# A change to a kernel

A Trainium2 kernel in raw Bass. Each change is traced through the code before it is run; then its result is given, and at the end why.

## The inputs

From the reference program:

~~~python
D_MODEL = 1024
BATCH = 1
SEQ = 256
DEPTH = 2
GRID_W = 64
CTX_LEN = 256
ROPE_BASE = 10000.0
LN_EPS = 1e-5
DEEPNORM_ALPHA = (2 * DEPTH) ** 0.25
DEEPNORM_BETA = (8 * DEPTH) ** -0.25
N_EVEN = (DEPTH + 1) // 2
N_ODD = DEPTH // 2
H_A = 4
DK_A = D_MODEL // 8
DV_A = D_MODEL // 8
CHUNK_A = 128
RET_EXP_FWD = 5.0
RET_EXP_BWD = 5.5
H_B = 4
DK_B = D_MODEL // 16
DV_B = D_MODEL // 8
GLA_RANK = 16
GLA_TAU = 16.0
CHUNK_B = 64
AB_SPLITS = (H_A * DK_A, H_A * DK_A, H_A * DV_A, H_A * DV_A,
             H_B * DK_B, H_B * DK_B, H_B * DV_B, H_B * DV_B, GLA_RANK, GLA_RANK)
AB_IN = sum(AB_SPLITS)
AB_OUT = H_A * DV_A + H_B * DV_B
H_C = 8
DH_C = D_MODEL // 16
DV_C = 2 * DH_C
Q_BLOCK = 128
C_SPLITS = (H_C * 2 * DH_C, H_C * 2 * DH_C, H_C * DV_C)
C_IN = sum(C_SPLITS)
C_OUT = H_C * DV_C
LAMBDA_STD = 0.1
N_GROUPS = 4
EXPERTS_PER_GROUP = 8
N_EXPERTS = N_GROUPS * EXPERTS_PER_GROUP
TOP_K_EXPERT = 2
D_EXPERT = D_MODEL // 2
MOE_BLOCK = 128
N_ODD_2 = DEPTH // 2
def setup_inputs(seed=0):
    out = dict(first_inputs(seed))
    for name, value in second_inputs(seed + 1).items():
        if name != "x":
            out[name + "_2"] = value
    return out
def setup_inputs(seed=0):
    import zlib
    import numpy as np
    out = dict(_drawn_inputs(seed))
    spreads = {}
    factors = {'ada_b': 7.418,
     'ln1_b': 3.44,
     'ln2_b': 3.356,
     'ab_w_lr_f': 7.678,
     'ab_b_lr_f': 24.279,
     'ab_w_lr_b': 6.684,
     'ab_b_lr_b': 8.0,
     'ab_gn_a': 8.0,
     'ab_gn_b': 8.0,
     'c_lq1': 7.359,
     'c_lk1': 6.981,
     'c_lq2': 8.0,
     'c_lk2': 6.637,
     'c_subln_g': 8.0,
     'moe_b_grp': 8.0,
     'moe_b_rexp': 8.0,
     'ctx_2': 4.907,
     'a_q_ln_g_2': 8.0,
     'a_kv_ln_g_2': 8.0,
     'a_w_uq_2': 2.962,
     'a_w_uk_2': 3.304,
     'a_q_norm_g_2': 8.0,
     'a_k_norm_g_2': 8.0,
     'b_conf_dw_b_2': 8.0,
     'b_conf_ln_g_2': 42.873,
     'b_conf_ln_b_2': 119.047,
     'norm2_g_2': 5.653}
    for name, (base, spread) in spreads.items():
        noise = np.random.default_rng([zlib.crc32(name.encode()), seed]).standard_normal(out[name].shape)
        drawn = base * np.exp(spread * noise) if base else spread * noise
        out[name] = jnp.asarray(drawn.astype(out[name].dtype))
    for name, factor in factors.items():
        out[name] = (out[name] * factor).astype(out[name].dtype)
    return out
~~~

## The kernel

This version passes the check below. Parts that the changes do not touch are left out, as marked.

~~~python
from contextlib import ExitStack
import math
import numpy as np
import concourse.bass as bass
from concourse import mybir
from concourse.alu_op_type import AluOpType as ALU
F32 = mybir.dt.float32
BF16 = mybir.dt.bfloat16
I32 = mybir.dt.int32
U32 = mybir.dt.uint32
ACT = mybir.ActivationFunctionType
# ... lines 12 to 17 stand in the diff
R = 6
SLOT = 2048
# ... lines 20 to 25 left out
NE = NG * EPG
# ... lines 27 to 79 left out
class Count:
    def __init__(self, sem):
        self.sem, self.base, self.total = sem, 0, 0
    def up(self, times=1):
        self.total += times
        return self.sem
    def at(self, k):
        return self.base + k
def dims(ap, *free):
# ... lines 89 to 101 stand in the diff
        def count(name):
            c = Count(ctx.enter_context(nc.semaphore(name)))
            self.counts.append(c)
            return c
        self.bank = [ctx.enter_context(nc.psum_tensor(f"bank{i}", [P, 512], F32)) for i in range(8)]
        self.ring = sb("ring", R * SLOT)
        self.xres = sb("xres", 4 * D)
        self.mod = sb("mod", 6 * D)
        self.actT = sb("actT", KT * T)
        self.misc = sb("misc", 5 * P)
        self.scx = sb("scx", KT * P)
        self.cols = sb("cols", 64)
        self.stat = sb("stat", 512)
        self.pw = sb("pw", 64)
        self.arena = sb("arena", ARENA)
        self.ident = self.misc[:, 0:P]
        self.before = self.misc[:, P:2 * P]
        self.ones = self.misc[:, 2 * P:3 * P]
# ... lines 120 to 126 stand in the diff
        self.dve_done = count("dve_done")
        self.pool_done = count("pool_done")
        self.params_in = count("params_in")
        self.dve_chain = count("dve_chain")
        self.act_chain = count("act_chain")
        self.pool_chain = count("pool_chain")
# ... lines 133 to 144 stand in the diff
        return self.nc.Block(no_gpsimd_drain=True)
    def linker(self, eng, chain):
        def link(ins):
            ins.then_inc(chain.up(), 1)
            eng.wait_ge(chain.sem, chain.total)
        return link
    def plan(self, src, k, n):
        self.W.append((src, k, n))
    def plan_linear(self, w, n0, n1, width=512, ks=4):
        kt = w.shape[0] // P
        for c in range(n0, n1, width):
            e = min(c + width, n1)
# ... lines 157 to 191 stand in the diff
        with self.stage() as block:
            @block.tensor
            def _(pe):
                g0 = 0
                for ci, (ns, tiles, ncols) in enumerate(chunks):
                    kts = sum(self.W[self.used + j][1] for j in range(ns))
                    kt = 0
                    for j in range(ns):
                        self.arrived(pe, self.used)
                        sl, kk = self.slot(self.used), self.W[self.used][1]
                        for n, m in enumerate(tiles):
                            bank = groups[g0 + n][2]
                            earlier = [q for q in range(g0) if groups[q][2] == bank]
                            if j == 0 and earlier:
                                pe.wait_ge(*out_of(earlier[-1]))
# ... lines 207 to 213 left out
                        else:
                            mm.then_inc(self.weights_used.up(), 1)
                            self.frees(self.used, self.weights_used)
                        kt += kk
                        self.used += 1
# ... lines 219 to 229 stand in the diff
                    if on_act:
                        act.wait_ge(self.pe_done.sem, self.pe_done.at(g + 1))
                        nc.scalar.activation(dest(ci, m), self.bank[bank][:, 0:chunks[ci][2]],
# ... lines 233 to 248 stand in the diff
        groups = [(t, g, 4 if 4 * g + 4 <= nb else nb - 4 * g) for t in range(nt) for g in range(G)]
        assert len(groups) <= 8
        with self.stage() as block:
# ... lines 252 to 255 left out
            @block.vector
# ... lines 257 to 262 stand in the diff
                    dst, bank = taken(dve, n)
                    nc.vector.tensor_scalar(dst, bank, scale, None, ALU.mult)
            @block.scalar
            def _(act):
                for n in range(0, len(groups), 2):
                    dst, bank = taken(act, n)
                    nc.scalar.activation(dst, bank, ACT.Copy, scale=scale)
# ... lines 270 to 317 left out
    def st_add_norm(self, y, nt, i_gate, g_row, b_row, buf, finish=None):
        nc = self.nc
        with self.stage() as block:
            @block.gpsimd
            def _(pool):
                self.load_params(pool, [(buf[:, 0:D], rows_to_all(g_row, D)), (buf[:, D:2 * D], rows_to_all(b_row, D))])
                self.rstd(pool, nt, self.dve_done.at(1))
# ... lines 325 to 330 stand in the diff
                for t in range(nt):
# ... lines 332 to 340 left out
                dve.wait_ge(self.params_in.sem, self.params_in.at(32))
                for t in range(nt):
                    ins = nc.vector.tensor_tensor(self.x_tile(t), self.x_tile(t), buf[:, 0:D], ALU.mult)
# ... lines 344 to 387 stand in the diff
# ... lines 388 to 395 left out
    def mixer_ab(self):
        nc, I = self.nc, self.I
        O, VA, G, QKB, VB, LRT, QBT, XX = 0, 4096, 6144, 10240, 12288, 14336, 14848, 16896
# ... lines 399 to 403 left out
        def dest(c, t):
# ... lines 405 to 412 stand in the diff
            def _(pool):
                self.load_params(pool, [(A(rope_at, 512).rearrange("p (t n) -> p t n", t=2),
                                         I["k_rope_a"].rearrange("(t p) n -> p t n", p=P))])
            @block.tensor
            def _(pe):
                self.arrived(pe, self.used)
                sl = self.slot(self.used)
# ... lines 420 to 425 left out
                for t in range(4):
                    for q in range(4):
                        mm = nc.tensor.transpose(self.bank[1 + t][:, q * P:(q + 1) * P],
                                                 A(QKB + t * 512 + q * P, P), self.ident)
# ... lines 430 to 436 stand in the diff
                nc.scalar.activation(self.arena[0:32, LRT:LRT + 512], self.bank[0][0:32, :], ACT.Copy)
# ... lines 438 to 441 left out
            def _(dve):
                link = self.linker(dve, self.dve_chain)
                dve.wait_ge(self.params_in.sem, self.params_in.at(16))
# ... lines 445 to 452 left out
            def _(pool):
                self.load_params(pool, [(A(TAB[2 * i], 2048), I["k_ret"][:, 2048 * i:2048 * (i + 1)]) for i in range(2)])
# ... lines 455 to 496 left out
            def _(act):
                for h in range(4):
                    act.wait_ge(self.sem["mix_done"].sem, self.sem["mix_done"].at(h + 1))
                    nc.scalar.activation(dims(A(O + h * P, 1), [D, 4], [1, P]), self.bank[6 + h % 2][:, :],
                                         ACT.Copy).then_inc(self.act_done.up(), 1)
        LA, GT = XX, XX + 2048
        QD, KD, KTT, KTOK = XX + 3200, XX + 4224, XX + 5248, XX + 6272
# ... lines 504 to 514 left out
            def _(pe):
                pe.wait_ge(self.params_in.sem, self.params_in.at(80))
                for t in range(4):
                    nc.tensor.matmul(self.bank[t][:, :], self.arena[0:32, LRT + t * P:LRT + (t + 1) * P],
                                     wlr(slice(0, 32), 0, 512), start=True, stop=True).then_inc(self.pe_done.up(), 1)
# ... lines 520 to 532 left out
            def _(act):
                act.wait_ge(self.dve_done.sem, self.dve_done.at(1))
                nc.scalar.activation(self.actT[:, 0:2048], self.actT[:, 0:2048], ACT.Exp, scale=-1.0).then_inc(self.act_done.up(), 1)
                act.wait_ge(self.act_done.sem, self.act_done.at(1))
                nc.scalar.activation(self.actT[:, 0:2048], self.actT[:, 0:2048], ACT.Ln, bias=1.0).then_inc(self.act_done.up(), 1)
# ... lines 538 to 544 left out
            def _(pool):
                self.load_params(pool, [(A(GN, 512), rows_to_all(I["ab_gn_a"][0], 512)), (A(GN + 512, 512), rows_to_all(I["ab_gn_b"][0], 512))])
                self.rstd(pool, 32, self.dve_done.at(1))
            @block.scalar
            def _(act):
                nc.scalar.activation(A(XX + 1024, 4096), A(G, 4096), ACT.Silu).then_inc(self.act_done.up(), 1)
# ... lines 551 to 575 left out
    def gla_pair(self, pair, at):
        nc, A = self.nc, self.A
        QT, KTb = at["QBT"] + pair * T, at["QBT"] + 2 * T + pair * T
        LA, GT, QD, KD, KTT, KTOK = at["LA"], at["GT"], at["QD"], at["KD"], at["KTT"], at["KTOK"]
        actT = self.actT
# ... lines 581 to 689 left out
    def plan_experts(self, layer):
        for p in range(NE // 2):
            for src, k, n in self.pair_sources(layer, p):
                self.plan(src, k, n)
# ... lines 694 to 707 left out
        nc, I, A, misc = self.nc, self.I, self.A, self.misc
# ... lines 709 to 824 left out
    def experts(self, layer, nt, part):
        nc, A, bank, sm = self.nc, self.A, self.bank, self.sem
        YS, Q, PW, PK, XS, SG, HH, HT, RS, WT = MOE_BUFFERS
        Y = 0
        PAIRS = NE // 2
# ... lines 830 to 846 left out
        with self.stage() as block:
# ... lines 848 to 856 left out
            def _(pe):
                pe.wait_ge(sm["pick_ready"].sem, sm["pick_ready"].at(1))
                gather_pair().then_inc(sm["gather_done"].up(), 1)
            @block.scalar
            def _(act):
                act.wait_ge(sm["gather_done"].sem, sm["gather_done"].at(1))
                take_tokens().then_inc(sm["xs_ready"].up(), 1)
        with self.stage() as block:
# ... lines 865 to 875 left out
# ... lines 876 to 890 stand in the diff
# ... lines 891 to 893 left out
                last = self.pair_sources(layer, PAIRS - 1)
# ... lines 895 to 909 stand in the diff
# ... lines 910 to 981 left out
            def _(pe):
                for n in range(2 * nt):
                    nc.tensor.matmul(bank[n][:, :], A(Q + n // 2 * P, P), A(YS + n % 2 * 512, 512),
                                     start=True, stop=True).then_inc(self.pe_done.up(), 1)
            @block.vector
            def _(dve):
                for n in range(2 * nt):
                    dve.wait_ge(self.pe_done.sem, self.pe_done.at(n + 1))
                    y = A(Y + n * 512, 512)
                    nc.vector.tensor_tensor(y, y, bank[n][:, :], ALU.add)
# ... lines 992 to 1016 left out
        nc, A, bank = self.nc, self.A, self.bank
# ... lines 1018 to 1127 left out
    def st_attention(self, n, ncomp, operands, value, scale, dv, out_at, P0, lam=None):
        nc, A, sm, bank = self.nc, self.A, self.sem, self.bank
# ... lines 1130 to 1230 left out
    def st_unmix(self, buf):
        nc = self.nc
        with self.stage() as block:
            @block.gpsimd
# ... lines 1235 to 1240 stand in the diff
                nc.vector.tensor_copy(self.xres[:, 0:2 * D], buf)
    def mixer_c(self):
        nc, I, A = self.nc, self.I, self.A
        QR, K, V, QT, KTT, O, XX = 0, 2048, 6144, 10240, 12288, 16384, 18432
        self.st_transpose(lambda t: A(t * D, D), 4, self.put_mixed, self.modulated(lambda t: A(t * D, D), 0))
        self.st_unmix(A(0, 2048))
# ... lines 1247 to 1254 stand in the diff
            @block.gpsimd
            def _(pool):
# ... lines 1257 to 1262 stand in the diff
                dve.wait_ge(self.params_in.sem, self.params_in.at(80))
# ... lines 1264 to 1273 left out
                dve.wait_ge(self.act_done.sem, self.act_done.at(1))
                nc.vector.scalar_tensor_tensor(A(LAM, 8), A(LAM, 8), LAM_INIT, A(LAM + 8, 8), ALU.add, ALU.subtract)
            @block.scalar
            def _(act):
                act.wait_ge(self.dve_done.sem, self.dve_done.at(1))
                nc.scalar.activation(A(LAM, 16), A(LAM, 16), ACT.Exp).then_inc(self.act_done.up(), 1)
# ... lines 1280 to 1290 left out
            def _(pool):
                self.load_params(pool, [(A(GN, D), rows_to_all(I["c_subln_g"][0], D))])
                self.rstd(pool, 16, self.dve_done.at(1))
# ... lines 1294 to 1307 left out
    def st_rms_mod(self, src, z, nt, g_row, i_shift, G):
        nc, A = self.nc, self.A
        with self.stage() as block:
            @block.gpsimd
            def _(pool):
                self.load_params(pool, [(A(G, D), rows_to_all(g_row, D))])
                self.rstd(pool, nt, self.dve_done.at(1))
            @block.vector
            def _(dve):
                link = self.linker(dve, self.dve_chain)
# ... lines 1318 to 1323 stand in the diff
                for t in range(nt):
# ... lines 1325 to 1328 left out
    def st_add(self, y, nt, i_gate):
        nc = self.nc
        with self.stage() as block:
# ... lines 1332 to 1337 stand in the diff
                for t in range(nt):
                    nc.vector.tensor_tensor(self.x_tile(t), self.x_tile(t), y(t), ALU.add)
    def st_group_rms(self, rows, G, g_row, width, more=None):
        nc, A = self.nc, self.A
        n = len(rows)
        with self.stage() as block:
            @block.gpsimd
            def _(pool):
                self.load_params(pool, [(A(G, width), rows_to_all(g_row, width))])
                self.rstd(pool, n, self.dve_done.at(1))
            @block.vector
            def _(dve):
                link = self.linker(dve, self.dve_chain)
                self.moments(link, lambda i: [rows[i]], n, RMS_EPS, False).then_inc(self.dve_done.up(), 1)
                dve.wait_ge(self.params_in.sem, self.params_in.at(16))
# ... lines 1353 to 1355 left out
    def mixer_mla(self):
        nc, I, A = self.nc, self.I, self.A
        CQ, KV, UF, CQT, CKT, QM, KM, VM = 0, 768, 1920, 2944, 3712, 4736, 6272, 9344
        QT, KTT, FT, O, XX = 11392, 13440, 17536, 19584, 20608
        Z = 0
        with self.stage() as block:
            @block.gpsimd
            def _(pool):
                self.load_params(pool, [(self.arena[0:64, Z + t * D:Z + (t + 1) * D],
# ... lines 1365 to 1370 stand in the diff
        self.st_linear(lambda m, k: self.actT[:, k * T + m * P:k * T + m * P + P],
# ... lines 1372 to 1377 left out
        self.st_linear(lambda m, k: A(CQT + k * SEQ + m * P, P), [(1, [0, 1], 384)] * 2, lambda c, t: A(QM + 768 * t + 384 * c, 384))
# ... lines 1379 to 1384 stand in the diff
                    nc.vector.tensor_copy(dims(A(KM + 768 * t, 1), [96, 8], [1, 64]), dims(A(XX + 512 * t, 1), [64, 8], [1, 64]))
                    nc.vector.tensor_copy(dims(A(KM + 768 * t + 64, 1), [96, 8], [1, 32]), dims(A(KV + 288 * t + 256, 1), [0, 8], [1, 32]))
# ... lines 1387 to 1391 left out
            def _(pool):
                self.load_params(pool, [(A(XX, 128).rearrange("p (t n) -> p t n", t=2), I["k_rope_m"].rearrange("(t p) n -> p t n", p=P)),
                                        (A(DT, 1024), I["k_dft_tok"]), (A(DC, 256), I["k_dft_ch"])])
# ... lines 1395 to 1435 left out
        I, H = self.I, 256
# ... lines 1437 to 1443 left out
    def ffn(self, l):
        nc, I, A, bank, sm = self.nc, self.I, self.A, self.bank, self.sem
# ... lines 1446 to 1451 left out
        with self.stage() as block:
            @block.tensor
            def _(pe):
# ... lines 1455 to 1482 left out
                for j in range(n):
                    if j + 1 < n:
                        gateup(j + 1)
# ... lines 1486 to 1492 stand in the diff
# ... lines 1493 to 1495 left out
                    nc.scalar.activation(A(SG + 512 * (j % 2), 512), bank[2 * (j % 2)][:, :], ACT.Silu).then_inc(silu_done.up(), 1)
            @block.vector
            def _(dve):
                link = self.linker(dve, self.dve_chain)
                for j in range(n):
# ... lines 1501 to 1503 left out
# ... lines 1504 to 1509 stand in the diff
                nc.vector.tensor_tensor(self.xres[:, 0:2 * D], self.xres[:, 0:2 * D], A(TMP, 2048), ALU.add)
    def mixer_conv(self):
        nc, I, A, bank, actT = self.nc, self.I, self.A, self.bank, self.actT
# ... lines 1513 to 1517 left out
        rows = [("b_conf_dw_2", 31), ("b_sc_dw_2", 3), ("b_conf_dw_b_2", 1), ("b_conf_ln_g_2", 1), ("b_conf_ln_b_2", 1)]
        with self.stage() as block:
            @block.tensor
            def _(pe):
# ... lines 1522 to 1535 left out
                pe.wait_ge(self.params_in.sem, self.params_in.at(80))
                for c in range(4):
                    mm = nc.tensor.transpose(bank[6][:, 64 * c:64 * c + 37], self.arena[0:37, RW + c * P:RW + (c + 1) * P], self.ident[0:37, 0:37])
# ... lines 1539 to 1545 stand in the diff
                for name, k in rows:
                    src = I[name][0] if k > 1 else I[name]
# ... lines 1548 to 1551 left out
            def _(act):
                for j in range(0, 10, 2):
                    act.wait_ge(self.pe_done.sem, self.pe_done.at(j + 1))
                    nc.scalar.activation(A(U + 512 * j, 512), bank[j % 6][:, :], ACT.Sigmoid if j == 2 else ACT.Copy).then_inc(self.act_done.up(), 1)
# ... lines 1556 to 1565 left out
        with self.stage() as block:
# ... lines 1567 to 1611 left out
            def _(act):
                act.wait_ge(self.dve_done.sem, self.dve_done.at(3))
                nc.scalar.activation(A(CV, 1024), A(CV, 1024), ACT.Sqrt).then_inc(self.act_done.up(), 1)
# ... lines 1615 to 1619 left out
# ... lines 1620 to 1636 stand in the diff
        self.plan_linear(I["a_w_uq_2"][0].rearrange("r h d -> r (h d)"), 0, 768, width=384)
        self.plan_linear(I["a_w_uk_2"][0].rearrange("r h d -> r (h d)"), 0, 512)
# ... lines 1639 to 1683 stand in the diff
# ... lines 1684 to 1686 left out
    I = {n: nc.dram_tensor(n, a.shape, mybir.dt.from_np(a.dtype), kind="ExternalInput").ap() for n, a in arrays.items()}
# ... lines 1688 to 1691 left out
~~~

## The check

Each version is built for the chip and then run in the instruction-level simulator with its race detector on. The run must end, and the outputs must be finite and agree with the reference within bounds. A version can fail by a data race, a semaphore race, a deadlock, NaN or inf, wrong values, a read of memory that it has not written, or a refusal by the build. The simulator fills memory that was never written with NaN and refuses most reads of bytes that still belong to an earlier tile.

## Change 1, to the kernel above

~~~diff
--- before.py
+++ after.py
@@ -12,6 +12,10 @@
 AX_X = mybir.AxisListType.X
 P = 128
 D = 1024
+AB_CHUNKS = [[0, 1, 2, 3]] * 7
+AB_ROUNDS = [(0, 1), (0, 2), (1, 0), (1, 1), (1, 2), (2, 0), (2, 1)]
+C_CHUNKS = [[0, 1]] * 2 + [[0, 1, 2, 3]] * 4
+C_ROUNDS = [(2, 2), (3, 0), (3, 1), (3, 2)]
 KT = D // P
 SEQ = 256
 T = 2 * SEQ
@@ -89,13 +93,13 @@
     return bass.AP(tensor=ap.tensor, offset=ap.offset, ap=[list(ap.ap[0])] + [list(f) for f in free])
 def rows_to_all(ap_row, n):
     return bass.AP(tensor=ap_row.tensor, offset=ap_row.offset, ap=[[0, P], [1, n]])
-def build_program(nc, I, out, debug=None):
+def build_program(nc, I, out):
     ctx = ExitStack()
     with ctx:
-        Program(nc, ctx, I, out, debug).run()
+        Program(nc, ctx, I, out).run()
 class Program:
-    def __init__(self, nc, ctx, I, out, debug):
-        self.nc, self.I, self.out, self.debug = nc, I, out, debug
+    def __init__(self, nc, ctx, I, out):
+        self.nc, self.I, self.out = nc, I, out
         def sb(name, n, dt=F32, p=P):
             return ctx.enter_context(nc.sbuf_tensor(name, [p, n], dt))
         self.counts = []
@@ -120,7 +124,6 @@
         self.iota = self.misc[:, 3 * P:4 * P]
         self.mean_of = self.misc[:, 4 * P:5 * P]
         self.loaded = [ctx.enter_context(nc.semaphore(f"loaded{i}")) for i in range(R)]
-        self.freed = {}
         self.weights_used = count("weights_used")
         self.pe_done = count("pe_done")
         self.act_done = count("act_done")
@@ -133,12 +136,17 @@
         self.sem = {n: count(n) for n in (
             "silu_done", "h_ready", "gather_done", "xs_ready", "pick_ready",
             "weigh_ready", "turned", "turn_out", "ys_ready", "sum_done", "added", "exp_done", "max_done",
+            "vec_in", "bias_in", "x_in", "mods_in", "ada_bias", "ada_done", "ada_added", "ada_stored",
             "score_done", "h_turned", "hT_ready", "pieces_used", "gateup_done", "down_done", "mix_done", "aT_ready", "o_out", "o_done", "stored", "ov_loaded")}
         self.ov = [([ctx.enter_context(nc.semaphore(f"ov{l}_weights{j}")) for j in range(6)],
                     *(ctx.enter_context(nc.semaphore(f"ov{l}_{n}")) for n in ("pe", "act", "dve", "slots_free"))) for l in range(2)]
         self.W = []
         self.sent = 0
         self.used = 0
+        self.place = []
+        self.slot_loads = [0] * R
+        self.released = [(s, None, 0) for s in range(R)]
+        self.mods = nc.dram_tensor("mods_scratch", (4 * 2 * 6 * D,), F32).ap()
     def stage(self):
         for c in self.counts:
             c.base = c.total
@@ -157,35 +165,43 @@
             for k in range(0, kt, ks):
                 kk = min(ks, kt - k)
                 self.plan(w[k * P:(k + kk) * P, c:e].rearrange("(k p) n -> p k n", p=P), kk, e - c)
+    def assign(self, upto):
+        while len(self.place) < min(upto, len(self.W)) and self.released:
+            s, sem, value = self.released.pop(0)
+            self.place.append((s, self.slot_loads[s], sem, value))
+            self.slot_loads[s] += 1
     def slot(self, i):
+        self.assign(i + 1)
         _, k, n = self.W[i]
-        s = i % R
+        s = self.place[i][0]
         return self.ring[:, s * SLOT:s * SLOT + k * n].rearrange("p (k n) -> p k n", k=k)
-    def feed(self, sp, upto):
-        while self.sent < min(upto, len(self.W)):
+    def feed(self, sp):
+        self.assign(len(self.W))
+        while self.sent < len(self.place):
             i = self.sent
-            if i >= R:
-                sem, value = self.freed[i - R]
+            s, _, sem, value = self.place[i]
+            if sem is not None:
                 sp.wait_ge(sem, value)
-            sp.dma_start(self.slot(i), self.W[i][0]).then_inc(self.loaded[i % R], 16)
+            sp.dma_start(self.slot(i), self.W[i][0]).then_inc(self.loaded[s], 16)
             self.sent += 1
     def arrived(self, pe, i):
-        pe.wait_ge(self.loaded[i % R], 16 * (i // R + 1))
+        self.assign(i + 1)
+        s, earlier, _, _ = self.place[i]
+        pe.wait_ge(self.loaded[s], 16 * (earlier + 1))
     def frees(self, w, c):
-        self.freed[w] = (c.sem, c.total)
+        self.released.append((self.place[w][0], c.sem, c.total))
     def load_params(self, pool, pairs):
         for dst, src in pairs:
             pool.dma_start(dst, src, allow_slow_non_contiguous=True).then_inc(self.params_in.up(16), 16)
     def A(self, off, n):
         assert off + n <= ARENA, (off, n)
         return self.arena[:, off:off + n]
-    def st_linear(self, lhsT, chunks, dest, add=None, params=None):
+    def st_linear(self, lhsT, chunks, dest):
         nc = self.nc
-        first = self.used
         groups = []
         for ci, (ns, tiles, _) in enumerate(chunks):
             for n, m in enumerate(tiles):
-                groups.append((ci, m, 4 * (ci % 2) + n, add is None and len(groups) % 2 == 0))
+                groups.append((ci, m, 4 * (ci % 2) + n, len(groups) % 2 == 0))
         def out_of(g):
             c = self.act_done if groups[g][3] else self.dve_done
             return c.sem, c.at(sum(x[3] == groups[g][3] for x in groups[:g + 1]))
@@ -219,11 +235,7 @@
                     g0 += len(tiles)
             @block.sync
             def _(sp):
-                self.feed(sp, self.used + R)
-            if params:
-                @block.gpsimd
-                def _(pool):
-                    self.load_params(pool, params)
+                self.feed(sp)
             @block.scalar
             def _(act):
                 for g, (ci, m, bank, on_act) in enumerate(groups):
@@ -233,16 +245,117 @@
                                              ACT.Copy).then_inc(self.act_done.up(), 1)
             @block.vector
             def _(dve):
-                if params:
-                    dve.wait_ge(self.params_in.sem, self.params_in.at(16 * len(params)))
                 for g, (ci, m, bank, on_act) in enumerate(groups):
                     if not on_act:
                         dve.wait_ge(self.pe_done.sem, self.pe_done.at(g + 1))
-                        src = self.bank[bank][:, 0:chunks[ci][2]]
-                        if add is None:
-                            nc.vector.tensor_copy(dest(ci, m), src).then_inc(self.dve_done.up(), 1)
-                        else:
-                            nc.vector.tensor_tensor(dest(ci, m), src, add(ci, m), ALU.add).then_inc(self.dve_done.up(), 1)
+                        nc.vector.tensor_copy(dest(ci, m), self.bank[bank][:, 0:chunks[ci][2]]).then_inc(self.dve_done.up(), 1)
+    def spread(self, n, groups):
+        return [(g + 1) * n // groups - g * n // groups for g in range(groups)]
+    def plan_hosting(self, w, chunks, rounds):
+        share = self.spread(8 * len(rounds), sum(len(tiles) for _, tiles in chunks))
+        units = [(l, r, k) for l, r in rounds for k in range(KT)]
+        g = 0
+        for c, tiles in chunks:
+            self.plan_linear(w, c, c + 512)
+            for _ in tiles:
+                for _ in range(share[g]):
+                    self.plan_ada(*units.pop(0))
+                g += 1
+    def plan_ada(self, l, r, k):
+        w = (self.I["ada_w"], self.I["ada_w_2"])[l // 2][l % 2]
+        self.plan(w[k * P:(k + 1) * P, 2048 * r:2048 * (r + 1)].rearrange("(k p) n -> p k n", p=P), 1, 2048)
+    def st_linear_hosting(self, lhsT, chunks, dest, rounds):
+        nc, sm = self.nc, self.sem
+        groups = [(ci, m) for ci, tiles in enumerate(chunks) for m in tiles]
+        share = self.spread(8 * len(rounds), len(groups))
+        units = [(n, l, r, k) for n, (l, r) in enumerate(rounds) for k in range(KT)]
+        after, at = [], 0
+        for n in share:
+            after.append(units[at:at + n])
+            at += n
+        ada_done, ada_added, ada_bias, ada_stored = (sm[n] for n in ("ada_done", "ada_added", "ada_bias", "ada_stored"))
+        kept = self.scx[:, 512:1024]
+        def out_of(g):
+            c = self.act_done if g % 2 == 0 else self.dve_done
+            return c.sem, c.at(g // 2 + 1)
+        with self.stage() as block:
+            @block.tensor
+            def _(pe):
+                def ada(n, l, r, k):
+                    if k == 0 and n >= 2:
+                        pe.wait_ge(ada_added.sem, ada_added.at(n - 1))
+                    self.arrived(pe, self.used)
+                    sl = self.slot(self.used)
+                    for j in range(4):
+                        mm = nc.tensor.matmul(self.bank[6 + n % 2][32 * j:32 * j + 32, :],
+                                              self.scx[:, 256 * (l // 2) + 32 * k:256 * (l // 2) + 32 * k + 32],
+                                              sl[:, 0, 512 * j:512 * j + 512], start=(k == 0), stop=(k == KT - 1))
+                    c = ada_done if k == KT - 1 else self.weights_used
+                    mm.then_inc(c.up(), 1)
+                    self.frees(self.used, c)
+                    self.used += 1
+                g = 0
+                for tiles in chunks:
+                    a = self.used
+                    self.arrived(pe, a)
+                    self.arrived(pe, a + 1)
+                    halves = [self.slot(a), self.slot(a + 1)]
+                    self.used += 2
+                    for m in tiles:
+                        if g >= 6:
+                            pe.wait_ge(*out_of(g - 6))
+                        for k in range(KT):
+                            mm = nc.tensor.matmul(self.bank[g % 6][:, :], lhsT(m, k), halves[k // 4][:, k % 4, :],
+                                                  start=(k == 0), stop=(k == KT - 1))
+                        mm.then_inc(self.pe_done.up(), 1)
+                        if m == tiles[-1]:
+                            self.frees(a, self.pe_done)
+                            self.frees(a + 1, self.pe_done)
+                        for unit in after[g]:
+                            ada(*unit)
+                        g += 1
+            @block.sync
+            def _(sp):
+                self.feed(sp)
+            @block.gpsimd
+            def _(pool):
+                for n, (l, r) in enumerate(rounds):
+                    b = (self.I["ada_b"], self.I["ada_b_2"])[l // 2][l % 2]
+                    if n:
+                        pool.wait_ge(ada_stored.sem, ada_stored.at(32 * n))
+                    for j in range(4):
+                        pool.dma_start(kept[32 * j:32 * j + 32, :], bass.AP(tensor=b.tensor, offset=b.offset + 2048 * r + 512 * j,
+                                                                          ap=[[0, 32], [1, 512]])).then_inc(ada_bias.up(16), 16)
+                    pool.wait_ge(ada_added.sem, ada_added.at(n + 1))
+                    for v in range(2):
+                        pool.dma_start(bass.AP(tensor=self.mods.tensor, offset=self.mods.offset + (2 * l + v) * 6 * D + 2048 * r,
+                                               ap=[[512, 4], [1, 512]]), kept[16 * v:16 * v + 97:32, :]).then_inc(ada_stored.up(16), 16)
+                pool.wait_ge(ada_stored.sem, ada_stored.total)
+            @block.scalar
+            def _(act):
+                for g in range(0, len(groups), 2):
+                    act.wait_ge(self.pe_done.sem, self.pe_done.at(g + 1))
+                    nc.scalar.activation(dest(*groups[g]), self.bank[g % 6][:, :], ACT.Copy).then_inc(self.act_done.up(), 1)
+            @block.vector
+            def _(dve):
+                for g in range(len(groups)):
+                    if g % 2:
+                        dve.wait_ge(self.pe_done.sem, self.pe_done.at(g + 1))
+                        nc.vector.tensor_copy(dest(*groups[g]), self.bank[g % 6][:, :]).then_inc(self.dve_done.up(), 1)
+                    for n, l, r, k in after[g]:
+                        if k == KT - 1:
+                            dve.wait_ge(ada_bias.sem, ada_bias.at(64 * (n + 1)))
+                            dve.wait_ge(ada_done.sem, ada_done.at(n + 1))
+                            nc.vector.tensor_tensor(kept, self.bank[6 + n % 2][:, :], kept, ALU.add).then_inc(ada_added.up(), 1)
+    def load_mod(self, sp, l, lo, hi, vecs):
+        p = P // len(vecs)
+        for half, v in enumerate(vecs):
+            sp.dma_start(self.mod[p * half:p * half + p, lo * D:hi * D],
+                         bass.AP(tensor=self.mods.tensor, offset=self.mods.offset + (2 * l + v) * 6 * D + lo * D,
+                                 ap=[[0, p], [1, (hi - lo) * D]])).then_inc(self.sem["mods_in"].up(16), 16)
+    def mod_here(self, dve):
+        if self.sem["mods_in"].total:
+            dve.wait_ge(self.sem["mods_in"].sem, self.sem["mods_in"].total)
     def st_transpose(self, src, nt, put, prep=None, nb=KT, bw=P, scale=1.0):
         nc = self.nc
         G = -(-nb // 4)
@@ -257,6 +370,7 @@
             def _(dve):
                 link = self.linker(dve, self.dve_chain)
                 if prep:
+                    self.mod_here(dve)
                     for t in range(nt):
                         prep(link, t).then_inc(self.dve_done.up(), 1)
                 for n in range(1, len(groups), 2):
@@ -325,6 +439,7 @@
             @block.vector
             def _(dve):
                 link = self.linker(dve, self.dve_chain)
+                self.mod_here(dve)
                 for t in range(nt):
                     ins = nc.vector.tensor_tensor(y(t), y(t), self.mod_row(i_gate), ALU.mult)
                 link(ins)
@@ -344,44 +459,61 @@
                 link(ins)
                 for t in range(nt):
                     nc.vector.tensor_tensor(self.x_tile(t), self.x_tile(t), buf[:, D:2 * D], ALU.add)
-    def st_ada(self, n_chunks, cvecs, bias_row, first=0):
-        nc = self.nc
-        with self.stage() as block:
-            @block.vector
-            def _(dve):
-                for half, v in enumerate(cvecs):
-                    ins = nc.vector.tensor_copy(dims(self.scx[:, 64 * half:], [P, KT], [1, 64]),
-                                                dims(self.cols[:, 8 * v:], [1, KT], [0, 64]))
-                ins.then_inc(self.dve_done.up(), 1)
-        lo, n = first * 512, n_chunks * 512
-        self.st_linear(lambda m, k: self.scx[:, k * P:(k + 1) * P], [(2, [0], 512)] * n_chunks,
-                       lambda c, m: self.mod[:, lo + c * 512:lo + (c + 1) * 512],
-                       lambda c, m: self.mod[:, lo + c * 512:lo + (c + 1) * 512],
-                       [(self.mod[:, lo:lo + n], rows_to_all(bias_row[lo:lo + n], n))])
-    def st_setup(self):
+    def st_start(self):
         nc, I = self.nc, self.I
         vecs = [I["c"], I["c_ctx"], I["c_2"], I["c_ctx_2"]]
+        WIDE, RAW = 20480, 21504
+        vec_in, bias_in, x_in = (self.sem[n] for n in ("vec_in", "bias_in", "x_in"))
         with self.stage() as block:
             @block.sync
             def _(sp):
-                self.feed(sp, R)
+                self.feed(sp)
             @block.gpsimd
             def _(pool):
                 nc.gpsimd.memset(self.pw[:, :], -0.5)
+            @block.tensor
+            def _(pe):
+                pe.wait_ge(vec_in.sem, vec_in.at(80))
+                nc.tensor.transpose(self.bank[7][:, 0:32], self.arena[0:32, RAW:RAW + P], self.ident[0:32, 0:32]).then_inc(self.pe_done.up(), 1)
+                pe.wait_ge(self.dve_done.sem, self.dve_done.at(1))
+                for k in range(KT):
+                    self.arrived(pe, self.used)
+                    sl = self.slot(self.used)
+                    for n in range(4):
+                        mm = nc.tensor.matmul(self.bank[n][:, :], self.arena[:, WIDE + k * P:WIDE + (k + 1) * P],
+                                              sl[:, 0, 512 * n:512 * n + 512], start=(k == 0), stop=(k == KT - 1))
+                    c = self.pe_done if k == KT - 1 else self.weights_used
+                    mm.then_inc(c.up(), 1)
+                    self.frees(self.used, c)
+                    self.used += 1
+            @block.scalar
+            def _(act):
                 for v, src in enumerate(vecs):
-                    flat = bass.AP(tensor=src.tensor, offset=src.offset, ap=[[1, P], [P, KT]])
-                    self.load_params(pool, [(self.cols[:, 8 * v:8 * v + 8], flat)])
-                pool.wait_ge(self.params_in.sem, self.params_in.at(64))
-                self.load_params(pool, [(self.misc[:, :], I["k_misc"])] +
-                    [(self.xres[64 * s:64 * s + 64, :].rearrange("p (t d) -> p t d", t=4),
-                      I[n][0].rearrange("(t p) d -> p t d", p=64)) for s, n in enumerate(("x", "ctx"))])
-                pool.wait_ge(self.params_in.sem, self.params_in.at(112))
-            @block.scalar
-            def _(act):
-                act.wait_ge(self.params_in.sem, self.params_in.at(64))
-                nc.scalar.activation(self.stat[:, 0:32], self.cols[:, 0:32], ACT.Silu).then_inc(self.act_done.up(), 1)
-                act.wait_ge(self.act_done.sem, self.act_done.at(1))
-                nc.scalar.activation(self.cols[:, 0:32], self.stat[:, 0:32], ACT.Copy)
+                    act.dma_start(self.arena[8 * v:8 * v + 8, RAW:RAW + P],
+                                  bass.AP(tensor=src.tensor, offset=src.offset, ap=[[P, KT], [1, P]])).then_inc(vec_in.up(16), 16)
+                act.dma_start(self.misc[:, :], I["k_misc"]).then_inc(vec_in.up(16), 16)
+                act.dma_start(self.mod[:, 0:2048], rows_to_all(I["ada_b"][0][0:2048], 2048)).then_inc(bias_in.up(16), 16)
+                for s, n in enumerate(("x", "ctx")):
+                    act.dma_start(self.xres[64 * s:64 * s + 64, :].rearrange("p (t d) -> p t d", t=4),
+                                  I[n][0].rearrange("(t p) d -> p t d", p=64)).then_inc(x_in.up(16), 16)
+                act.wait_ge(self.pe_done.sem, self.pe_done.at(1))
+                nc.scalar.activation(self.cols[:, 0:32], self.bank[7][:, 0:32], ACT.Silu).then_inc(self.act_done.up(), 1)
+            @block.vector
+            def _(dve):
+                dve.wait_ge(self.act_done.sem, self.act_done.at(1))
+                for v in range(2):
+                    ins = nc.vector.tensor_copy(dims(self.arena[:, WIDE + 64 * v:], [P, KT], [1, 64]),
+                                                dims(self.cols[:, 8 * v:], [1, KT], [0, 64]))
+                ins.then_inc(self.dve_done.up(), 1)
+                for v in range(4):
+                    nc.vector.tensor_copy(dims(self.scx[:, 256 * (v // 2) + 16 * (v % 2):], [32, KT], [1, 16]),
+                                          dims(self.cols[:, 8 * v:], [1, KT], [0, 16]))
+                dve.wait_ge(bias_in.sem, bias_in.at(16))
+                dve.wait_ge(self.pe_done.sem, self.pe_done.at(2))
+                for n in range(4):
+                    nc.vector.tensor_tensor(self.mod[:, 512 * n:512 * n + 512], self.bank[n][:, :],
+                                            self.mod[:, 512 * n:512 * n + 512], ALU.add)
+                dve.wait_ge(x_in.sem, x_in.at(32))
     def rope(self, link, view, n, step, width, quarter, cos, sin, tmp):
         nc, m = self.nc, width // quarter // 2
         t1, t2 = tmp[:, 0:n * width], tmp[:, n * width:2 * n * width]
@@ -405,8 +537,7 @@
             off = [O + t * D, O + t * D + 512, VA + t * 512, G + t * D, QKB + t * 512, VB + t * 512,
                    G + t * D + 512][c]
             return A(off, 512)
-        self.st_linear(lambda m, k: self.actT[:, k * T + m * P:k * T + m * P + P],
-                       [(2, [0, 1, 2, 3], 512)] * 7, dest)
+        self.st_linear_hosting(lambda m, k: self.actT[:, k * T + m * P:k * T + m * P + P], AB_CHUNKS, dest, AB_ROUNDS)
         rope_at = XX + 4096
         with self.stage() as block:
             @block.gpsimd
@@ -430,7 +561,9 @@
                     mm.then_inc(self.pe_done.up(), 1)
             @block.sync
             def _(sp):
-                self.feed(sp, self.used + R)
+                self.load_mod(sp, 0, 2, 6, (0, 1))
+                self.load_mod(sp, 1, 0, 2, (0, 1))
+                self.feed(sp)
             @block.scalar
             def _(act):
                 act.wait_ge(self.pe_done.sem, self.pe_done.at(1))
@@ -876,15 +1009,17 @@
             weigh_ready, b_we = per_turn("weigh_ready", 1)
             turn_out, b_to = per_turn("turn_out", 1)
             added, b_ad = per_turn("added", 2 * nt)
-            slot_of = lambda m: self.ring[:, (start + m) % R * SLOT:((start + m) % R + 1) * SLOT]
+            home = [self.place[start + m][0] for m in range(R)]
+            earlier = [self.place[start + m][1] for m in range(R)]
+            slot_of = lambda m: self.ring[:, home[m % R] * SLOT:(home[m % R] + 1) * SLOT]
             @block.sync
             def _(sp):
                 def load(p, m, sources):
                     src, k, n = sources[m % 12]
                     if m % 2 == 0:
                         sp.wait_ge(pieces_used, p * 6 + (b_pu + (m - R) // 2 + 1))
-                    sp.dma_start(slot_of(m).rearrange("p (k n) -> p k n", k=k), src).then_inc(self.loaded[(start + m) % R], 16)
-                assert self.sent == start + R and R == 6
+                    sp.dma_start(slot_of(m).rearrange("p (k n) -> p k n", k=k), src).then_inc(self.loaded[home[m % R]], 16)
+                assert self.sent == len(self.place) == start + R and R == 6 and not self.released
                 with sp.Fori(0, PAIRS - 1) as p:
                     now, later = self.pair_sources(layer, p), self.pair_sources(layer, p + 1)
                     for m in range(6, 12):
@@ -895,15 +1030,17 @@
                 for m in range(6, 12):
                     src, k, n = last[m]
                     sp.wait_ge(pieces_used, 6 * (PAIRS - 1) + b_pu + (m - R) // 2 + 1)
-                    sp.dma_start(slot_of(m).rearrange("p (k n) -> p k n", k=k), src).then_inc(self.loaded[(start + m) % R], 16)
-                    self.freed[start + 12 * (PAIRS - 1) + m] = (pieces_used, 6 * (PAIRS - 1) + b_pu + m // 2 + 1)
+                    sp.dma_start(slot_of(m).rearrange("p (k n) -> p k n", k=k), src).then_inc(self.loaded[home[m % R]], 16)
+                    self.released.append((home[m % R], pieces_used, 6 * (PAIRS - 1) + b_pu + m // 2 + 1))
                 self.sent = self.used = start + 12 * PAIRS
-                self.feed(sp, self.used + R)
+                self.place += [None] * (12 * PAIRS - R)
+                for m in range(R):
+                    self.slot_loads[home[m]] = earlier[m] + 2 * PAIRS
+                self.feed(sp)
             @block.tensor
             def _(pe):
                 def arrived(p, m):
-                    w = start + m
-                    pe.wait_ge(self.loaded[w % R], p * 32 + 16 * (w // R + 1))
+                    pe.wait_ge(self.loaded[home[m % R]], p * 32 + 16 * (earlier[m % R] + m // R + 1))
                 with pe.Fori(0, PAIRS) as p:
                     pe.wait_ge(xs_ready, p + b_xs)
                     for j in range(4):
@@ -1235,6 +1372,9 @@
             def _(pool):
                 self.load_params(pool, [(buf[64 * (t % 2):64 * (t % 2) + 64, (t // 2) * D:(t // 2 + 1) * D],
                                          self.xres[0:64, t * D:(t + 1) * D]) for t in range(4)])
+            @block.sync
+            def _(sp):
+                self.load_mod(sp, 1, 2, 6, (0,))
             @block.vector
             def _(dve):
                 dve.wait_ge(self.params_in.sem, self.params_in.at(64))
@@ -1247,8 +1387,7 @@
         def dest(c, t):
             base = (QR, K, V)[c // 2]
             return A(base + t * D + 512 * (c % 2), 512)
-        self.st_linear(lambda m, k: self.actT[:, k * T + m * P:k * T + m * P + P],
-                       [(2, [0, 1], 512)] * 2 + [(2, [0, 1, 2, 3], 512)] * 4, dest)
+        self.st_linear_hosting(lambda m, k: self.actT[:, k * T + m * P:k * T + m * P + P], C_CHUNKS, dest, C_ROUNDS)
         LQ = XX + 2048 + 256
         LAM = LQ + 2048
         with self.stage() as block:
@@ -1257,6 +1396,9 @@
                 self.load_params(pool, [(A(XX, 256).rearrange("p (t n) -> p t n", t=2), I["k_rope_c"].rearrange("(t p) n -> p t n", p=P))] +
                                  [(A(LQ + 512 * i, 512), rows_to_all(I[n][0].rearrange("h d -> (h d)"), 512))
                                   for i, n in enumerate(("c_lq1", "c_lk1", "c_lq2", "c_lk2"))])
+            @block.sync
+            def _(sp):
+                self.load_mod(sp, 2, 0, 2, (0, 1))
             @block.vector
             def _(dve):
                 link = self.linker(dve, self.dve_chain)
@@ -1318,6 +1460,7 @@
                 self.moments(link, lambda t: [src(t)[:, 0:512], src(t)[:, 512:D]], nt, RMS_EPS, False).then_inc(self.dve_done.up(), 1)
                 dve.wait_ge(self.params_in.sem, self.params_in.at(16))
                 dve.wait_ge(self.pool_done.sem, self.pool_done.at(1))
+                self.mod_here(dve)
                 for t in range(nt):
                     ins = nc.vector.scalar_tensor_tensor(z(t), src(t), self.stat[:, t:t + 1], A(G, D), ALU.mult, ALU.mult)
                 link(ins)
@@ -1332,6 +1475,7 @@
             @block.vector
             def _(dve):
                 link = self.linker(dve, self.dve_chain)
+                self.mod_here(dve)
                 for t in range(nt):
                     ins = nc.vector.tensor_tensor(y(t), y(t), self.mod_row(i_gate), ALU.mult)
                 link(ins)
@@ -1365,6 +1509,9 @@
                                          self.xres[64 * (t % 2):64 * (t % 2) + 64, (t // 2) * D:(t // 2 + 1) * D]) for t in range(4)] +
                     [(self.arena[64:128, Z:Z + 4 * D].rearrange("p (t d) -> p t d", t=4), I["ctx_2"][0].rearrange("(t p) d -> p t d", p=64))])
                 pool.wait_ge(self.params_in.sem, self.params_in.at(80))
+            @block.sync
+            def _(sp):
+                self.load_mod(sp, 2, 2, 6, (0,))
         z = lambda t: A(Z + t * D, D)
         self.st_rms_mod(z, z, 4, I["norm1_g_2"][0], 0, 4096)
         self.st_transpose(z, 4, self.put_mixed)
@@ -1379,6 +1526,9 @@
         self.st_linear(lambda m, k: A(CKT + k * T + m * P, P), [(1, [0, 1, 2, 3], 512)] * 2,
                        lambda c, t: A(XX + 512 * t, 512) if c == 0 else A(VM + 512 * t, 512))
         with self.stage() as block:
+            @block.sync
+            def _(sp):
+                self.load_mod(sp, 3, 0, 2, (0,))
             @block.vector
             def _(dve):
                 for t in range(4):
@@ -1486,7 +1636,7 @@
                     down(j)
             @block.sync
             def _(sp):
-                self.feed(sp, self.used + R)
+                self.feed(sp)
             @block.scalar
             def _(act):
                 for j in range(n):
@@ -1504,6 +1654,7 @@
                     nc.vector.tensor_tensor(A(H + 512 * (j % 2), 512), A(SG + 512 * (j % 2), 512), bank[2 * (j % 2) + 1][:, :],
                                             ALU.mult).then_inc(h_ready.up(), 1)
                 dve.wait_ge(down_done.sem, down_done.at(n))
+                self.mod_here(dve)
                 for q in range(4):
                     ins = nc.vector.tensor_tensor(A(TMP + 512 * q, 512), bank[4 + q][:, :], self.mod_row(5)[:, (q % 2) * 512:(q % 2) * 512 + 512], ALU.mult)
                 link(ins)
@@ -1539,7 +1690,8 @@
                 mm.then_inc(self.pe_done.up(), 1)
             @block.sync
             def _(sp):
-                self.feed(sp, self.used + R)
+                self.load_mod(sp, 3, 2, 6, (0,))
+                self.feed(sp)
             @block.gpsimd
             def _(pool):
                 at, pairs = 0, []
@@ -1620,17 +1772,15 @@
         self.st_add(lambda t: A(t * D, D), 2, 2)
     def run(self):
         I = self.I
-        for l in range(2):
-            self.plan_linear(I["ada_w"][l], 0, 6 * D)
-            if l == 0:
-                self.plan_linear(I["ab_w_in"][0], 0, 3584)
-                self.plan_linear(I["ab_w_in"][0], 3584, 3616, ks=8)
-                self.plan_linear(I["ab_w_out"][0], 0, D)
-            else:
-                self.plan_linear(I["c_w_qkv"][0], 0, 3 * D)
-                self.plan_linear(I["c_w_out"][0], 0, D)
-            self.plan_experts(l)
-        self.plan_linear(I["ada_w_2"][0], 0, 6 * D)
+        for k in range(KT):
+            self.plan_ada(0, 0, k)
+        self.plan_hosting(I["ab_w_in"][0], [(512 * n, tiles) for n, tiles in enumerate(AB_CHUNKS)], AB_ROUNDS)
+        self.plan_linear(I["ab_w_in"][0], 3584, 3616, ks=8)
+        self.plan_linear(I["ab_w_out"][0], 0, D)
+        self.plan_experts(0)
+        self.plan_hosting(I["c_w_qkv"][0], [(512 * n, tiles) for n, tiles in enumerate(C_CHUNKS)], C_ROUNDS)
+        self.plan_linear(I["c_w_out"][0], 0, D)
+        self.plan_experts(1)
         w = I["a_w_in_2"][0]
         for lo, hi in ((0, 384), (384, 672), (672, 1184)):
             self.plan_linear(w, lo, hi)
@@ -1639,45 +1789,26 @@
         self.plan_linear(I["a_w_uv_2"][0].rearrange("r h d -> r (h d)"), 0, 512)
         self.plan_linear(I["a_w_out_2"][0], 0, D)
         self.plan_ffn(0)
-        self.plan_linear(I["ada_w_2"][1], 0, 6 * D)
         self.plan_linear(I["b_w_in_2"][0], 0, 2560, width=256, ks=8)
         self.plan_linear(I["b_w_out_2"][0], 0, D)
         self.plan_ffn(1)
-        self.st_setup()
-        self.st_ada(12, (0, 1), I["ada_b"][0])
+        self.st_start()
         self.mixer_ab()
-        if self.stop("l0mix", 4): return
         self.moe(0, 4)
-        if self.stop("l0", 4): return
-        self.st_ada(4, (0, 1), I["ada_b"][1])
-        self.st_ada(8, (0, 0), I["ada_b"][1], first=4)
         self.mixer_c()
-        if self.stop("l1mix", 2): return
         self.moe(1, 2)
-        if self.stop("l1", 2): return
-        self.st_ada(4, (2, 3), I["ada_b_2"][0])
-        self.st_ada(8, (2, 2), I["ada_b_2"][0], first=4)
         self.mixer_mla()
-        if self.stop("b2mix", 2): return
         self.ffn(0)
-        self.st_ada(12, (2, 2), I["ada_b_2"][1])
         self.mixer_conv()
-        if self.stop("b2conv", 2): return
         self.ffn(1)
         self.store(2)
         assert self.used == len(self.W)
-    def stop(self, name, nt):
-        if self.debug == name:
-            self.W = self.W[:self.sent]
-            self.store(nt)
-            return True
     def store(self, nt):
         nc = self.nc
         with self.stage() as block:
             @block.sync
             def _(sp):
-                rows = self.out[0] if not self.debug else self.out
-                sp.dma_start(rows.rearrange("(t p) d -> p t d", p=P), self.xres[:, 0:nt * D].rearrange("p (t d) -> p t d", t=nt)).then_inc(self.sem["stored"].up(16), 16)
+                sp.dma_start(self.out[0].rearrange("(t p) d -> p t d", p=P), self.xres[:, 0:nt * D].rearrange("p (t d) -> p t d", t=nt)).then_inc(self.sem["stored"].up(16), 16)
                 sp.wait_ge(self.sem["stored"].sem, self.sem["stored"].at(16))
 def kernel(**inputs):
     import concourse.bacc as bacc
~~~

### Trace

1. Hunks in order.
   - Constants AB_CHUNKS, AB_ROUNDS, C_CHUNKS and C_ROUNDS are added.
   - `debug` goes.
   - `self.freed` goes. New counters, `place`, `slot_loads`, `released` and a DRAM `mods_scratch` arrive.
   - Ring bookkeeping becomes `assign`/`slot`/`feed`/`arrived`/`frees` over a release list. `feed` loses its `upto` argument.
   - `st_linear` loses `add` and `params`.
   - `st_linear_hosting` uses banks 0-5 for the projection and banks 6-7 for ada. It uses `scx[:, 512:1024]` and the semaphores ada_bias/done/added/stored.
   - `load_mod` and `mod_here` use mods_in and `self.mod`.
   - `st_start` replaces `st_setup` and the first ada. It uses arena 20480..21632, banks 0-3 and 7, and ring pieces 0-7.
   - `experts` takes slots from `home` and `earlier`.
   - Various stages gain `load_mod` or `mod_here`. `run` is replanned.

2. Ring bookkeeping in general. `released` starts as six entries `(s, None, 0)`. Piece i takes release i-6 and waits for its semaphore, and `arrived` waits for 16*(earlier+1) on that slot. Piece 0 gives slot 0 and value 16; the second load of slot 0 gives 32. The SP wait follows the PE release, so no slot is overwritten early. The scheme holds provided `feed` is emitted after the releases it has to serve.

3. Hosting shares. AB: 56 units over 7*4=28 groups, 2 each. C: 32 units over 2+2+16=20 groups. `plan_hosting` and `st_linear_hosting` call the same `spread`, so the plan order matches use. At most two linear pieces are held while one ada piece is in use, below R=6. There `@block.tensor` is written before `@block.sync`, so `feed` sees every release of the stage.

4. Hosting PSUM. Round n writes bank 6+n%2, and `pe.wait_ge(ada_added.sem, ada_added.at(n - 1))` for n>=2 waits for the add of round n-2. The four outputs at partitions 0, 32, 64 and 96 are separate quadrants, so each `start` clears only its own bits. That agrees with the Trainium skill's PSUM page, where the zero region is bank by written quadrants. Group g reuses bank g%6 after `out_of(g - 6)`: for g=6 that is act_done 1, for g=27 it is group 21, dve_done 11. These are right.

5. `kept`. The bias for round n is sent after ada_stored 32n, the DVE waits for 64(n+1), and the store waits for ada_added n+1. For n=0 nothing precedes; for n=6 the waits are 192 and 448. Rows 16v, 16v+32, 16v+64 and 16v+96 give the four 512 columns of vector v. The scx weights end at 256+224+32=512, so they do not meet `kept`. Pool waits for the full ada_stored total before the stage ends, which orders the DRAM writes before later `load_mod` reads.

6. `load_mod`. Layer 0 rows 2-5 and layer 1 rows 0-1 load after the first transpose has used rows 0-1. Layer 1 rows 2-5 load in `st_unmix` after moe(0). `mod_here` waits for the running total before the shown readers. Whether left-out code overwrites `scx` between stages is not visible.

7. `experts`. After a stage whose feed follows its releases, len(place)=used+6, which suits the assertion. Each pair adds two loads per slot; p=0, m=6 waits 16*(earlier+2), and the end sets earlier+2*PAIRS. The values agree.

8. `st_start`, vectors. Four loads plus k_misc give vec_in 80. The transpose of [32,128] gives bank 7 columns 0:32, Silu fills cols, and the DVE fills WIDE+64v+128k and then scx. PE waits for dve_done 1. All of this can proceed.

9. `st_start`, weights. The plan begins `for k in range(KT): self.plan_ada(0, 0, k)`, eight pieces of one full slot each. How many does SP send in this stage? Its block comes first: `@block.sync def _(sp): self.feed(sp)`. At that point `released` holds only the six initial entries. `assign(len(self.W))` pops those six and stops on `and self.released`, so place has length 6. `while self.sent < len(self.place)` sends pieces 0-5, and sent=6.

10. PE is written afterwards, by hand.
    - k=0: `arrived` waits loaded[0]>=16, which is met. `frees` appends (0, weights_used, 1).
    - k=5: loaded[5]>=16, met.
    - k=6: `assign(7)` pops slot 0 and makes place[6]=(0, 1, weights_used, 1), so PE waits loaded[0]>=32.
    - k=7: loaded[1]>=32.

    No DMA for piece 6 exists in this stage, because nothing calls `feed` again inside it. loaded[0] stays at 16.

11. Could a later stage's feed rescue it? The next `feed` is in `st_linear_hosting`, after the st_transpose stage. Stages are `nc.Block`s, and later ones read earlier results with no waits of their own: the first transpose reads xres, whose only wait is `dve.wait_ge(x_in.sem, x_in.at(32))` inside `st_start`. The design relies on the engines joining at each block's end. SP reaches that join while PE sits at loaded[0]>=32; DVE also waits for pe_done 2, given only at k=7. SP never gets to the later feed.

12. Does the order in which bodies are traced matter? Were block bodies run later with tensor before sync, `feed` would see the releases. The printed code elsewhere places sync after tensor wherever `feed` needs that stage's releases (st_linear, hosting, the rope stage, ffn, conv). `experts` puts sync first but appends its own releases before feeding. This fits bodies run in written order. The old `st_setup` could feed first, since no PE consumed weights there.

13. Weighing. The missing loads of pieces 6 and 7 strike in the first stage on every schedule. The unseen lifetime of `scx` is only possible and comes later. The forecast is a hang: PE waits for a load that is never issued, and the other engines stop behind it.

Verdict before the run: it deadlocks (chance of passing: 12 in 100).

### Result

The version deadlocked.

~~~text
DeadlockException: Deadlock detected!
simulate(): machine quiescent with 41 timeline(s) still parked — deadlock:
  core 0 I-129: parked on SemWait { wait: SyncWait { sync_type: semaphore, id: 107, ant_name: Some("pe_done"), wait_mode: sem_ge_imm, wait_value: Some(2), wait_reg: None }, receive_overhead_ns: 7 }
  core 0 I-144: parked on SemWait { wait: SyncWait { sync_type: semaphore, id: 97, ant_name: Some("barrier_Pool_Activation_PE_DVE_SP_release"), wait_mode: sem_ge_imm, wait_value: Some(1), wait_reg: None }, receive_overhead_ns: 4 }
[cut]
~~~

## Trying a fix

Steps 9 and 10 found this fault. The parked `pe_done` wait for 2 is the vector engine's wait for the k=7 matmul, which PE never reaches past `loaded[0]` at 32. The barrier release wait for 1 follows from that; the other parked timelines are cut.

~~~diff
--- before.py
+++ after.py
@@ -466,7 +466,4 @@
         vec_in, bias_in, x_in = (self.sem[n] for n in ("vec_in", "bias_in", "x_in"))
         with self.stage() as block:
-            @block.sync
-            def _(sp):
-                self.feed(sp)
             @block.gpsimd
             def _(pool):
@@ -487,4 +484,7 @@
                     self.frees(self.used, c)
                     self.used += 1
+            @block.sync
+            def _(sp):
+                self.feed(sp)
             @block.scalar
             def _(act):
~~~

With `feed` written after the tensor body, eight releases exist: two place pieces 6 and 7, and six place pieces 8 to 13. SP sends 14 pieces, and every wait is met by PE inside the stage; the last needs `pe_done` 2. `used` is 8, so the lead of six that `experts` asserts is kept. The remaining risk is a fault in the hosting stages or in unseen uses of `scx`, hidden until now. Chance of passing: 80 in 100.

The patched version passed the check.

The pass confirms that the sync body's place was the fault; the patched version was not run on a chip. The patch cures the fault: the loads of pieces 6 and 7 are now issued in the stage that waits for them, behind waits the ring needs. It gives up no part of the change. The risk named for the hosting stages and `scx` did not show in this check.

## Why change 1 failed

The rule that decides the case comes from the code: `feed` serves only the releases already recorded when its body is traced. The loads of pieces 6 and 7 left out there are written only by the next `feed`, in `st_linear_hosting`, behind a block end that PE cannot reach without them, so a chip would hang as well (not run). Before the change, `st_setup` fed R pieces by count and PE consumed none in that stage, so its place among the bodies did not matter.

The trace in hindsight. The forecast was right, and for the real cause. Steps 9 and 10 decided it, and step 11 named the vector wait that stayed parked. Step 12 inferred from the printed stages that bodies are traced in written order; moving the sync body turned the deadlock into a pass, which bears that out. Step 11 inferred the join at block end, and the parked barrier release agrees with it. The doubt in step 6 about left-out code writing `scx` was never a finding; the patched version has the same lines, and its pass shows correct values in the simulator only.

To carry over. When a feeder's explicit count is replaced by a list that other engine bodies fill while being traced, check in each stage that the feeder is traced after the releases it needs, and count the pieces consumed there against the pieces that the feeder has sent by the end of that stage; a piece that `assign` has placed is not yet sent.
